# A change to a kernel

A Trainium2 kernel in raw Bass. Each change is traced through the code before it is run; then its result is given, and at the end why.

## The inputs

From the reference program:

~~~python
D_MODEL = 2048
BATCH = 1
SEQ = 256
DEPTH = 2
N_MIXERS = 2
N_LAYERS_A = (DEPTH + 1) // 2
N_LAYERS_B = DEPTH // 2
DSA_PATTERNS = ((128, 1), (512, 4), (2048, 16))
DSA_GROUPS = len(DSA_PATTERNS)
DSA_HEADS = 16
DSA_HEAD_DIM = 128
DSA_WIDTH = DSA_HEADS * DSA_HEAD_DIM
DSA_BLOCK = 128
DSA_IN = 3 * DSA_GROUPS * DSA_WIDTH + DSA_WIDTH
MLA_HEADS = 16
MLA_Q_RANK = 512
MLA_KV_RANK = 512
MLA_NOPE = 128
MLA_ROPE = 64
MLA_V = 128
MLA_WIDTH = MLA_HEADS * MLA_V
MLA_IN = MLA_Q_RANK + MLA_KV_RANK + MLA_ROPE + MLA_WIDTH
MLA_QBLOCK = 128
ROPE_THETA = 10000.0
RMS_EPS = 1e-6
LN_EPS = 1e-5
DEEPNORM_ALPHA = (2 * DEPTH) ** 0.25
DEEPNORM_BETA = (8 * DEPTH) ** -0.25
CHUNK = 64
EPS = 1e-6
NEG = -1e30
CONV_K = 4
HD_A = 128
W_A = D_MODEL // 2
H_A = W_A // HD_A
LOOKBACK = 8
BAND = (LOOKBACK + 1) * CHUNK
REL_MAX = 256
H_B = 4
W_B = D_MODEL // 2
HD_B = W_B // H_B
FORGET_BIAS = 3.0
W_C = D_MODEL // 2
N_BLK_C = 8
BLK_C = W_C // N_BLK_C
C_RG = 8.0
HD_D = 128
def setup_inputs(seed=0):
    out = dict(first_inputs(seed))
    for name, value in second_inputs(seed + 1).items():
        if name != "x":
            out[name + "_2"] = value
    return out
def setup_inputs(seed=0):
    import zlib
    import numpy as np
    out = dict(_drawn_inputs(seed))
    spreads = {}
    factors = {'mla_q_norm': 8.0,
     'mla_kv_norm': 8.0,
     'ev_qn_gain_2': 8.0,
     'ev_kn_gain_2': 8.0,
     'ev_rel_bias_2': 4.734,
     'od_conv_c_b_2': 4.293,
     'od_gate_b_2': 6.961,
     'od_onorm_2': 3.558}
    for name, (base, spread) in spreads.items():
        noise = np.random.default_rng([zlib.crc32(name.encode()), seed]).standard_normal(out[name].shape)
        drawn = base * np.exp(spread * noise) if base else spread * noise
        out[name] = jnp.asarray(drawn.astype(out[name].dtype))
    for name, factor in factors.items():
        out[name] = (out[name] * factor).astype(out[name].dtype)
    return out
~~~

## The kernel

This version passes the check below. Parts that the changes do not touch are left out, as marked.

~~~python
from contextlib import ExitStack
import math
import numpy as np
import concourse.bass as bass
import concourse.mybir as mybir
F32 = mybir.dt.float32
F32R = mybir.dt.float32r
I32 = mybir.dt.int32
ALU = mybir.AluOpType
ACT = mybir.ActivationFunctionType
AX = mybir.AxisListType
P = 128
D = 2048
S = 256
TB = S // P
# ... lines 16 to 22 left out
LN_EPS = 1e-5
# ... lines 24 to 41 left out
    def up(self, name):
        assert self.names[self.n % len(self.names)] == name, (name, self.names[self.n % len(self.names)])
        self.n += 1
        return self.sem, 1
    def at(self, turn, name):
        return self.sem, turn * len(self.names) + self.place[name] + 1
# ... lines 48 to 107 left out
def row(v, n):
    return bass.AP(v.tensor, v.offset, [[0, P], [1, n]])
def flat(v):
    return v.rearrange("p a b -> p (a b)")
def build_program(nc, a, out, layers=(0, 1, 2, 3)):
    assert tuple(layers) == (0, 1, 2, 3)
    ctx = ExitStack()
    with ctx:
        def sb(name, shape, dt=F32):
            return ctx.enter_context(nc.sbuf_tensor(name, shape, dt))
        def marks(name, names):
            return Marks(ctx.enter_context(nc.semaphore(name)), names)
        def sem(name):
            return ctx.enter_context(nc.semaphore(name))
        raw = sb("raw", [P, 4, 4, N])
        whi = sb("whi", [P, 4, 2, N], F32R)
        wlo = sb("wlo", [P, 4, 2, N], F32R)
        xx = sb("xx", [P, 2, KT, S], F32R)
        xh, xl = xx[:, 0], xx[:, 1]
        x = sb("x", [P, TB, D])
        y = sb("y", [P, TB, D])
        ident = sb("ident", [P, P])
        ones = sb("ones", [P, P])
        nhalf = sb("nhalf", [P, 64])
        small = sb("small", [P, 256])
        stats = sb("stats", [P, TB, 4, 6])
        mv = sb("mv", [P, TB, 2])
        rstd = sb("rstd", [P, TB])
        hrstd = sb("hrstd", [P, TB])
        vec = sb("vec", [P, 256])
        cosb = sb("cosb", [P, TB, 64])
        sinb = sb("sinb", [P, TB, 64])
        WORK = 19200
        work = sb("work", [P, WORK])
        ps = ctx.enter_context(nc.psum_tensor("ps", [P, 8, N], F32))
        class Carve:
            def __init__(self, at=0):
                self.at = at
            def __call__(self, *shape):
                n = int(np.prod(shape))
                ap = work[:, self.at:self.at + n]
                self.at += n
                assert self.at <= WORK, self.at
                if len(shape) > 1:
                    names = "abcd"[:len(shape)]
                    ap = ap.rearrange(f"p ({' '.join(names)}) -> p {' '.join(names)}", **dict(zip(names, shape)))
                return ap
        raw_in = [sem(f"raw_in{j}") for j in range(4)]
        hi_done, lo_done, half_done = sem("hi_done"), sem("lo_done"), sem("half_done")
        x_in = [sem(f"x_in{q}") for q in range(4)]
        x_out = [sem(f"x_out{q}") for q in range(5)]
        vec_in, tab_in = sem("vec_in"), [sem("pos_in"), sem("inv_in")]
        ln_in, l2_in, l3_in = [sem("lng_in"), sem("lnb_in")], [sem("relb_in"), sem("ifb_in")], \
            [sem("gw_in"), sem("alog_in"), sem("dtb_in"), sem("onorm_in")]
        const = marks("const", "zero ident ones nhalf")
        setup_d = marks("setup_d", "zero vec")
        setup_p = marks("setup_p", "vec")
        rope_d = marks("rope_d", "pos ang*2 k0 k1 r*3 lim rc gt sub end")
        rope_a, rope_p = marks("rope_a", "raw tab"), marks("rope_p", "tab")
        m0_g = marks("m0_g", "iota zero band*7")
        m0_d = marks("m0_d", "bits0 low0 high0 bits1 low1 high1")
# ... lines 169 to 175 stand in the diff
        hd_p = marks("hd_p", "sc tp pv")
        hd_d = marks("hd_d", "mx nb rden fin")
        hd_a = marks("hd_a", "exp pt")
        e0_a, s0_d = marks("e0_a", "out*8"), marks("s0_d", "sum*6")
        p0_a = marks("p0_a", "vb z")
        p0_d = marks("p0_d", "t0 r0 t1 r1 t2 r2 t3 r3 t4 r4 t5 r5 z")
        p0_g = marks("p0_g", "cos*6")
        m1_g = marks("m1_g", "zero pad low high")
        la_a = marks("la_a", "out0 rows out2 tab sq*4")
        la_d = marks("la_d", "rows t k ms norm")
        la_g, la_p = marks("la_g", "pow"), marks("la_p", "tab")
        g1_a, g1_d = marks("g1_a", "half tanh"), marks("g1_d", "gate")
        ct_p, ct_a, ct_d = marks("ct_p", "t"), marks("ct_a", "hi"), marks("ct_d", "lo")
        e1_a = marks("e1_a", "out*4")
        p1_d = marks("p1_d", "t r")
        c2_d = marks("c2_d", "gq copy bias0 bias1")
        c2_g = marks("c2_g", "zero low high ones sel one")
        e2_a, e2_d = marks("e2_a", "q v tanh"), marks("e2_d", "gate")
        p2_a, p2_g, p2_p = marks("p2_a", "v sq copy*2"), marks("p2_g", "pow"), marks("p2_p", "turn*2")
        p2_d = marks("p2_d", "hb sum mean norm")
        mg_a = marks("mg_a", "rows read exp ln e")
        mg_d = marks("mg_d", "rows bias neg min relu lf rli rlf scan diff max e acol ecol")
        mg_p = marks("mg_p", "cols rli rlf acol ecol")
        va_g = marks("va_g", "one")
        e4_a = marks("e4_a", "q v o")
        p4_a, p4_p = marks("p4_a", "v copy*2 exp*2"), marks("p4_p", "turn*2 r sc pv")
        p4_d = marks("p4_d", "gate sel w*2 cols st den neg abs floor two rden fin")
        c3_g = marks("c3_g", "zero incl one strict upone upper row col rone")
        c3_d = marks("c3_d", "neg min relu sp sp1 sp2 sp4 gb xor b0 l0 b1 l1 b2 l2 b3 l3 b4 l4 b5 l5 b6 l6 diag")
        c3_a = marks("c3_a", "exp ln")
        dg_a = marks("dg_a", "rows read tanh al exp ln")
        dg_d = marks("dg_d", "rows beta dt neg min relu sp gg rg dec*2 dcol")
        dg_p = marks("dg_p", "cols rg dcol")
        x3_a, qk3_a, v3_a = marks("x3_a", "x"), marks("qk3_a", "qk"), marks("v3_a", "v")
        z3_a, z3_d = marks("z3_a", "tanh"), marks("z3_d", "z mul")
        rg_a = [marks(f"rg_a{i}", "cp c0 gate A asq th sqrt end") for i in range(2)]
        rg_p = [marks(f"rg_p{i}", "turn g st") for i in range(2)]
        rg_d = [marks(f"rg_d{i}", "c1 c2 conv X tw in scan") for i in range(2)]
        rg_g = [marks(f"rg_g{i}", "pad") for i in range(2)]
        dl_a = [marks(f"dl_a{i}", "cp0 cp1 q0 k0 cp2 v0 thq thk sq thv ex st mt0 mt1 m1 mt2 m2 mt3 m3 mt4 m4 mt5 m5 mt6 osq")
                for i in range(2)]
        dl_g = [marks(f"dl_g{i}", "pad pow diag opow") for i in range(2)]
        dl_p = [marks(f"dl_p{i}", "turn*3 ss r vt kk qk tr mt z1 t1 z2 d1 t2 z3 d2 t3 z4 d3 t4 z5 d4 t5 z6 d5 t6 u0 a10 u1 o")
                for i in range(2)]
        dl_d = [marks(f"dl_d{i}", "q1 q2 qc k1 k2 kc sq v1 v2 sk vc eps sv td e rb c2 rq u ad0 ad1 tq m "
                      "z1 z2 z3 z4 z5 z6 u0 a10 u1 od osum omean on fin") for i in range(2)]
        class L0:
            c = Carve()
            h = c(10, TB, HALF)
            t1, t2 = c(2, S), c(2, S)
            cosr, sinr = t1, t2
            qk = c(6, 2, S)
            vb = c(3, TB, HALF)
            zs = c(TB, HALF)
            sm, pt, mask = c(9 * P), c(9 * P), c(9 * P)
            c.at = 14592 + 1152
            cosa, sina = c(S), c(S)
            inv, pos = c(96), c(TB)
            ang, kk, r, rc, m = c(TB, 96), c(TB, 96), c(TB, 96), c(TB, 96), c(TB, 96)
            m0 = mask[:, 0:3 * P].rearrange("p (g k) -> p g k", g=3)
            m1 = mask[:, 3 * P:].rearrange("p (g k) -> p g k", g=3)
            iota = flat(t1)[:, 0:S].bitcast(I32)
            bits = flat(t2)[:, 0:S].bitcast(I32)
            w, w_out = a["dsa_w_in"][0], a["dsa_w_out"][0]
            BLOCKS = [(0, 0), (0, 1), (1, 0), (1, 1), (2, 0), (2, 1), (0, 2), (1, 2), (2, 2), (3, 0)]
        class L1:
# ... lines 242 to 254 left out
            squares = flat(qt[1]).rearrange("p (t n) -> p t n", t=TB)
# ... lines 256 to 283 left out
        class Lane:
            def __init__(self, c, i):
# ... lines 286 to 298 left out
                self.tanh = [flat(self.E)[:, 0:2 * S], flat(self.TRN)[:, 0:2 * S], flat(self.TRN)[:, 2 * S:]]
# ... lines 300 to 306 left out
        class L3:
# ... lines 308 to 325 left out
            rlow = flat(lane[1].E)[:, S:2 * S]
            rg, rone = flat(lane[1].E)[:, 0:S], flat(lane[1].TRN)[:, 0:S]
            w, w_out = a["od_w_in_2"][0], a["od_w_out_2"][0]
        LNC = Carve(WORK - 2 * D)
        ln_gain, ln_bias = LNC(D), LNC(D)
# ... lines 331 to 341 left out
        places, at = {}, 0
# ... lines 343 to 349 left out
        tokens = [slice(tb * P, (tb + 1) * P) for tb in range(TB)]
        def head_scales(h):
            return [small[:, 16 + 8 * (h % 4) + 2 * i:18 + 8 * (h % 4) + 2 * i] for i in range(4)]
        def x_there(layer, g):
            if layer == 0:
                return x_in[g // 2], 16
            return ln_d.at(layer - 1, f"x{g}") if layer < 3 else add_d.at(2, f"add{(0, 1, 2, 4)[g // 2]}")
# ... lines 357 to 369 left out
        def block_half(v):
            return flat(v).rearrange("p (t n) -> p t n", n=HALF)
# ... lines 372 to 378 left out
        def whole_half(v, n):
            return v[:, :, 0:n] if n > FEW else flat(v)[:, 0:8 * n].rearrange("p (t n) -> p t n", t=8)
        def low_at(n):
            return max(n, 32)
        def few_high(h, n):
            return flat(whi[:, h % 4])[:, 0:16 * low_at(n)].rearrange("p (t n) -> p t n", t=8)[:, :, 0:n]
        def few_low(h, n):
            return flat(whi[:, h % 4])[:, 0:16 * low_at(n)].rearrange("p (t n) -> p t n", t=8)[:, :, low_at(n):low_at(n) + n]
        def few_both(h, n):
            return flat(whi[:, h % 4])[:, 0:16 * low_at(n)].rearrange("p (t n) -> p t n", t=8)[:, :, 0:low_at(n) + n]
# ... lines 389 to 474 left out
        def tensor(pe):
# ... lines 476 to 496 left out
            def block_by_rows(side, bank, wait_x):
                for u in range(2):
                    if wait_x:
                        pe.wait_ge(*xt_d.at(4 * u + 3, "lo"))
                    for s in range(2):
# ... lines 502 to 504 left out
                        for t in range(4):
                            k = 8 * u + 4 * s + t
                            for c in range(2):
                                cols = slice(c * P, (c + 1) * P)
# ... lines 509 to 1053 left out
        def scalar(act):
# ... lines 1055 to 1125 left out
            def first_slab(layer):
                def normalise(q, tb):
                    v = x[:, tb, q * N:(q + 1) * N]
                    return act.activation(v, v, ACT.Identity, bias=hrstd[:, tb:tb + 1], scale=rstd[:, tb:tb + 1])
                act.wait_ge(*st_d.at(layer - 1, "h"))
                normalise(1, 0)
                turn_x(layer, (0,))
                normalise(1, 1).then_inc(*ln_a.up("q0"))
                normalise(2, 0)
                normalise(2, 1).then_inc(*ln_a.up("q1"))
                normalise(3, 0)
                turn_x(layer, (1,))
                normalise(3, 1).then_inc(*ln_a.up("q2"))
# ... lines 1139 to 1171 left out
            def scaled(dst, src):
                for tb in range(TB):
                    m = act.activation(dst(tb), src(tb), ACT.Copy, scale=rstd[:, tb:tb + 1])
                return m
# ... lines 1176 to 1184 left out
            def tables():
                yield from turns(6)
                act.wait_ge(*rope_d.at(0, "end"))
                for tb in range(TB):
                    for hf in range(2):
                        sg = 1.0 if hf == 0 else -1.0
                        o = slice(hf * 64, hf * 64 + 64)
                        act.activation(L0.cosr[:, tb, o], L0.rc[:, tb, 0:64], ACT.Sin)
                        act.activation(L0.sinr[:, tb, o], L0.r[:, tb, 0:64], ACT.Sin, scale=sg)
                        o = slice(hf * 32, hf * 32 + 32)
# ... lines 1195 to 1296 left out
            for slab in range(4):
                project(side, then=turning_c if slab == 3 else None)
                act.wait_ge(half_done, half[0])
                gate(slab, ps[:, 2 * (slab % 2):2 * (slab % 2) + 2, :], slice(slab * N, (slab + 1) * N), L1.scratch)
# ... lines 1301 to 1346 left out
            def gate_vectors():
                act.wait_ge(*mg_p.at(0, "cols"))
                act.wait_ge(*rms_d.at(0, "half"))
                scaled(lambda tb: L2.gif[:, tb], lambda tb: ps[:, 7, 8 * tb:8 * tb + 8]).then_inc(*mg_a.up("read"))
# ... lines 1351 to 1382 left out
            for pair in range(4):
# ... lines 1384 to 1390 left out
                scaled(lambda tb: L2.hqk[:, :, tb], lambda tb: ps[:, tb, :].rearrange("p (b c) -> p b c", b=2)) \
# ... lines 1392 to 1394 left out
                scaled(lambda tb: L2.hv[:, tb], lambda tb: ps[:, 2 + tb, 0:HALF]).then_inc(*e2_a.up("v"))
# ... lines 1396 to 1404 left out
            for s in range(2):
# ... lines 1406 to 1409 left out
                gate(4 + s, ps[:, 2 * s:2 * s + 2, :], slice(1024 + s * N, 1024 + (s + 1) * N), L2.scratch, hrstd)
            run(side)
            for head in range(4):
# ... lines 1413 to 1417 left out
                scaled(lambda tb: L2.mqk[:, tb], lambda tb: ps[:, tb, :]).then_inc(*e4_a.up("q"))
# ... lines 1419 to 1422 left out
                scaled(lambda tb: L2.hvo[:, tb, 0:256], lambda tb: ps[:, 2 + tb, 0:256]).then_inc(*e4_a.up("v"))
# ... lines 1424 to 1428 left out
            def lru(pair):
# ... lines 1430 to 1465 left out
                act.activation(flat(v.L), flat(v.L), ACT.Sqrt).then_inc(*rg_a[i].up("sqrt"))
# ... lines 1467 to 1471 left out
            def delta(pair):
# ... lines 1473 to 1494 left out
                for step, kind, out_, in_ in ((10, "q", v.tanh[0], v.QT), (16, "k", v.tanh[1], v.KT), (24, "v", v.tanh[2], v.VT)):
                    if kind == "v":
                        yield from to(23)
                        act.wait_ge(*dd.at(r, "sk"))
                        act.activation(flat(v.M), flat(v.QT), ACT.Square, scale=0.5)
                        act.activation(flat(v.Mt), flat(v.KT), ACT.Square, scale=0.5).then_inc(*da.up("sq"))
                    yield from to(step)
                    act.wait_ge(*dd.at(r, kind + "c"))
                    act.activation(out_, flat(in_), ACT.Tanh, scale=0.5).then_inc(*da.up("th" + kind))
# ... lines 1504 to 1516 left out
                act.copy(flat(v.Mt), ps[:, b, :]).then_inc(*da.up("mt0"))
                for l in range(1, 7):
                    yield from to(56 + 6 * l)
                    act.wait_ge(*dp.at(r, f"t{l}"))
                    act.copy(flat(v.Mt), ps[:, b, :]).then_inc(*da.up(f"mt{l}"))
                    if l < 6:
                        yield from to(58 + 6 * l)
                        act.wait_ge(*dp.at(r, f"d{l}"))
                        act.copy(flat(v.M), ps[:, b + 1, :]).then_inc(*da.up(f"m{l}"))
# ... lines 1526 to 1529 left out
            def delta_gates():
# ... lines 1531 to 1533 left out
                scaled(lambda tb: L3.ab[:, tb], lambda tb: ps[:, Q + 1, 16 * tb:16 * tb + 16]).then_inc(*dg_a.up("read"))
# ... lines 1535 to 1554 left out
            def arrived_x(half, b):
                scaled(lambda tb: L3.hx[:, 2 * half:2 * half + 2, tb],
                       lambda tb: ps[:, b + tb, :].rearrange("p (b c) -> p b c", b=2)).then_inc(*x3_a.up("x"))
            def arrived_qk(pair, b):
# ... lines 1559 to 1561 left out
                scaled(lambda tb: v.staged[:, 0:2, tb], lambda tb: ps[:, b + tb, :].rearrange("p (b c) -> p b c", b=2)) \
                    .then_inc(*qk3_a.up("qk"))
            def arrived_v(half, b):
                for i in range(2):
                    if half:
                        act.wait_ge(*dl_p[i].at(0, "vt"))
                    m = scaled(lambda tb: L3.lane[i].staged[:, 2, tb], lambda tb: ps[:, b + tb, i * HALF:(i + 1) * HALF])
# ... lines 1569 to 1579 left out
                act.wait_ge(half_done, half[0])
                arrived(which, 2 * (n % 2))
            last_product(3, side, fine=True)
        def vector(dve):
            half = [0]
            def split(h):
                if h >= 2 * len(widths):
                    return
                dve.wait_ge(hi_done, h + 1)
                n = widths[h // 2]
                hi = whi[:, h % 4, :, 0:n] if n > FEW else few_high(h, n)
                dve.tensor_tensor(wlo[:, h % 4, :, 0:n] if n > FEW else few_low(h, n),
                                  whole_half(raw[:, h // 2 % 4, 2 * (h % 2):2 * (h % 2) + 2], n),
                                  hi.bitcast(F32), ALU.subtract).then_inc(lo_done, 1)
            def unit(side, fine=False, then=None):
                for s in range(2):
                    split(half[0] + AHEAD)
                    for _ in range(3 if fine else 1):
                        next(side, None)
                    half[0] += 1
                    if s == 1 and then is not None:
                        then()
                    next(side, None)
            def few_columns(side, between=None):
                for s in range(2):
                    split(half[0] + AHEAD)
                    for _ in range(4):
                        next(side, None)
                    half[0] += 1
                    if s == 0 and between is not None:
                        between()
            def project(side, fine=False, then=None):
                for j in range(4):
                    unit(side, fine, then and then(j))
            def turn_x(layer, groups=range(8)):
                for g in groups:
                    dve.wait_ge(*xt_a.at(8 * layer + g, "hi"))
                    if layer < 2:
                        m = dve.tensor_tensor(xl[:, 2 * g:2 * g + 2, :], ps[:, 4 + g % 4, :].rearrange("p (l t) -> p l t", l=2),
                                              xh[:, 2 * g:2 * g + 2, :].bitcast(F32), ALU.subtract)
                    else:
                        for l in range(2):
                            k = 2 * g + l
                            m = dve.scalar_tensor_tensor(out=xl[:, k, :], in0=ps[:, 4 + g % 4, l * S:(l + 1) * S],
                                                         scalar=vcol(GAINS[layer], 1, k), in1=xh[:, k, :].bitcast(F32),
                                                         op0=ALU.mult, op1=ALU.subtract)
                    m.then_inc(*xt_d.up("lo"))
            def turning_x(layer):
                def then(j):
                    return (lambda: turn_x(layer, (2 * j, 2 * j + 1))) if j < 3 else None
                return then
            def turn_y(layer, i):
                place, bank = y_place(layer, i)
                dve.wait_ge(*yt_a.at(8 * layer + i, "hi"))
                dve.tensor_tensor(xl[:, 2 * place:2 * place + 2, :], ps[:, bank, :].rearrange("p (l t) -> p l t", l=2),
                                  xh[:, 2 * place:2 * place + 2, :].bitcast(F32), ALU.subtract).then_inc(*yt_d.up("lo"))
            def turning_y(layer):
                def then(j):
                    def turn():
                        for i in (2 * j, 2 * j + 1):
                            if i < EARLY[layer]:
                                turn_y(layer, i)
                    return turn
                return then
            def last_product(layer, side, alpha, fine=False):
                def more():
                    for i in range(EARLY[layer], 6):
                        turn_y(layer, i)
                def late():
                    run(side)
                    for i in (6, 7):
                        turn_y(layer, i)
                def add(q):
                    b = out_bank(q)
                    c = slice(q * N, (q + 1) * N)
                    dve.wait_ge(half_done, half[0])
                    dve.scalar_tensor_tensor(out=x[:, :, c], in0=x[:, :, c], scalar=alpha, in1=ps[:, b:b + 2, :],
                                             op0=ALU.mult, op1=ALU.add).then_inc(*add_d.up(f"add{q}"))
                    if alpha != 1.0:
                        dve.wait_ge(*add_d.at(layer, f"add{q}"))
                        for tb in range(TB):
                            m = dve.bn_stats(stats[:, tb, q], x[:, tb, c])
                def last_add():
                    c = slice(3 * N, D)
                    for tb in range(TB):
                        if tb == 0 and layer != 2:
                            dve.wait_ge(*out_p.at(min(layer, 2), "half"))
                        else:
                            dve.wait_ge(half_done, half[0])
                        dve.scalar_tensor_tensor(out=x[:, tb, c], in0=x[:, tb, c], scalar=alpha, in1=ps[:, out_bank(3) + tb, :],
# ... lines 1670 to 1678 stand in the diff
                add(2)
                if layer == 2:
                    project(nothing, fine, turning_x(3))
                    last_add()
                    return
                for j in range(3):
                    unit(nothing, fine)
                split(half[0] + AHEAD)
                half[0] += 2
                last_add()
            def first_slab(layer):
                turn = layer - 1
                def columns(g):
                    return slice(g * S, (g + 1) * S)
                def centred(g):
                    for tb in range(TB):
                        v = x[:, tb, columns(g)]
                        m = dve.scalar_tensor_tensor(out=v, in0=v, scalar=mv[:, tb, 0:1], in1=ln_gain[:, columns(g)],
                                                     op0=ALU.subtract, op1=ALU.mult)
                    m.then_inc(*ln_d.up(f"g{g}"))
                def scaled(g):
                    dve.wait_ge(*ln_d.at(turn, f"g{g}"))
                    for tb in range(TB):
                        v = x[:, tb, columns(g)]
                        m = dve.scalar_tensor_tensor(out=v, in0=v, scalar=rstd[:, tb:tb + 1], in1=ln_bias[:, columns(g)],
                                                     op0=ALU.mult, op1=ALU.add)
                    m.then_inc(*ln_d.up(f"x{g}"))
                def gain_and_bias(g):
                    v = x[:, :, columns(g)]
                    dve.wait_ge(*ln_a.at(turn, f"q{g // 2 - 1}"))
# ... lines 1709 to 1720 stand in the diff
                dve.wait_ge(*ln_g.at(turn, "pow"))
                dve.scalar_tensor_tensor(out=hrstd[:, :], in0=mv[:, :, 0], scalar=-1.0, in1=rstd[:, :],
                                         op0=ALU.mult, op1=ALU.mult).then_inc(*st_d.up("h"))
                scaled(0)
                centred(1)
                turn_x(layer, (0,))
                scaled(1)
                gain_and_bias(2)
                split(half[0] + AHEAD - 1)
                turn_x(layer, (1,))
                for g in range(8):
                    split(half[0] + AHEAD)
                    half[0] += 1
                    if g < 5:
                        gain_and_bias(g + 3)
                    if g < 6:
                        turn_x(layer, (g + 2,))
            def attend(h, parts, scale, fin, gap, last):
                mx, nb, den, rden = head_scales(h)
                dve.wait_ge(*hd_p.at(h, "sc"))
                if h:
                    dve.wait_ge(*hd_p.at(h - 1, "tp"))
                for tb, (s_, m_, w_) in enumerate(parts):
                    m = dve.tensor_tensor_reduce(w_, s_, m_, 1.0, LOWEST, ALU.add, ALU.max, mx[:, tb:tb + 1])
                m.then_inc(*hd_d.up("mx"))
                dve.wait_ge(*hd_d.at(h, "mx"))
                dve.tensor_scalar(nb, mx, -scale, None, ALU.mult).then_inc(*hd_d.up("nb"))
                dve.wait_ge(*hd_a.at(h, "exp"))
                dve.reciprocal(rden, den).then_inc(*hd_d.up("rden"))
                yield from turns(gap)
                yield
                dve.wait_ge(*hd_p.at(h, "pv"))
                dve.wait_ge(*hd_d.at(h, "rden"))
                fin(rden).then_inc(*hd_d.up("fin"))
                if last:
                    yield
            def gate(turn, c, scratch):
                dve.wait_ge(*g1_a.at(turn, "tanh"))
                dve.scalar_tensor_tensor(out=y[:, :, c], in0=scratch, scalar=1.0, in1=y[:, :, c],
                                         op0=ALU.add, op1=ALU.mult).then_inc(*g1_d.up("gate"))
            def squares(layer):
                yield from turns(6)
                dve.wait_ge(*rms_a.at(layer - 2, "sq"))
                dve.tensor_scalar(rstd[:, :], small[:, 0:2], 1.0 / D, EPS, ALU.mult, ALU.add).then_inc(*rms_d.up("mean"))
                dve.wait_ge(*rms_g.at(layer - 2, "pow"))
                dve.tensor_scalar(hrstd[:, :], rstd[:, :], 0.5, None, ALU.mult).then_inc(*rms_d.up("half"))
            def tables():
                yield from turns(6)
                dve.wait_ge(*setup_p.at(0, "vec"))
                dve.tensor_copy(vec[:, :], ps[:, 7, 0:2 * P]).then_inc(*setup_d.up("vec"))
                dve.wait_ge(tab_in[0], 16)
                dve.tensor_copy(L0.pos, small[:, 8:8 + TB].bitcast(I32)).then_inc(*rope_d.up("pos"))
                dve.wait_ge(tab_in[1], 16)
                dve.wait_ge(*rope_d.at(0, "pos"))
                for tb in range(TB):
                    dve.tensor_scalar(L0.ang[:, tb], L0.inv, L0.pos[:, tb:tb + 1], None, ALU.mult).then_inc(*rope_d.up(f"ang{tb}"))
                two_pi = 2 * math.pi
                c1 = 6.28125
                c2 = float(np.float32(math.floor((two_pi - c1) * 2.0 ** 22) / 2.0 ** 22))
                magic = 1.5 * 2.0 ** 23
                dve.wait_ge(*rope_d.at(0, "ang1"))
                dve.tensor_scalar(L0.kk, L0.ang, 1 / two_pi, magic, ALU.mult, ALU.add).then_inc(*rope_d.up("k0"))
                dve.wait_ge(*rope_d.at(0, "k0"))
                dve.tensor_scalar(L0.kk, L0.kk, magic, None, ALU.subtract).then_inc(*rope_d.up("k1"))
                for i, cc in enumerate((c1, c2, two_pi - c1 - c2)):
                    dve.wait_ge(*rope_d.at(0, f"r{i - 1}" if i else "k1"))
                    dve.scalar_tensor_tensor(out=L0.r, in0=L0.kk, scalar=-cc, in1=L0.r if i else L0.ang,
                                             op0=ALU.mult, op1=ALU.add).then_inc(*rope_d.up(f"r{i}"))
                lim = 3.1415925
                dve.wait_ge(*rope_d.at(0, "r2"))
                dve.tensor_scalar(L0.r, L0.r, lim, -lim, ALU.min, ALU.max).then_inc(*rope_d.up("lim"))
# ... lines 1792 to 1802 left out
            def rope0(pair):
                for n in range(6):
# ... lines 1805 to 1813 left out
                    for a_, b_ in ((slice(0, 64), slice(64, P)), (slice(64, P), slice(0, 64))):
# ... lines 1815 to 1864 left out
            def norms():
# ... lines 1866 to 1884 left out
                dve.wait_ge(*la_g.at(0, "pow"))
# ... lines 1886 to 1891 left out
            def attention1(quad):
# ... lines 1893 to 1895 left out
                for r in range(0, P, 32):
                    o = slice(r ^ 32, (r ^ 32) + 32)
# ... lines 1898 to 1920 left out
            def turning_c(s):
                def turn():
                    for g in range(2):
                        dve.wait_ge(*ct_a.at(2 * s + g, "hi"))
                        for l in range(2):
                            k = 4 * s + 2 * g + l
                            m = dve.scalar_tensor_tensor(out=xl[:, k, :], in0=ps[:, 4 + g, l * S:(l + 1) * S],
                                                         scalar=vcol(("mq", "mk")[s], 1, 2 * g + l), in1=xh[:, k, :].bitcast(F32),
                                                         op0=ALU.mult, op1=ALU.subtract)
# ... lines 1930 to 1936 left out
            for slab in range(4):
                project(side, then=turning_c if slab == 3 else None)
                gate(slab, slice(slab * N, (slab + 1) * N), L1.scratch)
# ... lines 1940 to 1953 left out
            def attention2(pair):
# ... lines 1955 to 1966 left out
                dve.wait_ge(*p2_g.at(pair, "pow"))
# ... lines 1968 to 1982 left out
            def gate_vectors():
# ... lines 1984 to 2003 left out
                dve.tensor_tensor_scan(L2.rb[0:4], L2.rone[0:4], L2.rlf[0:4], 0.0, ALU.mult, ALU.subtract).then_inc(*mg_d.up("scan"))
                dve.wait_ge(*mg_d.at(0, "scan"))
                dve.tensor_tensor(L2.ra[0:4], L2.rli[0:4], L2.rb[0:4], ALU.subtract).then_inc(*mg_d.up("diff"))
# ... lines 2007 to 2015 left out
            def mlstm(head):
                c = slice(1024 + head * 256, 1024 + (head + 1) * 256)
# ... lines 2018 to 2074 left out
            for pair in range(4):
# ... lines 2076 to 2079 left out
                c = slice(pair * HALF, (pair + 1) * HALF)
# ... lines 2081 to 2085 left out
            for s in range(2):
                project(side)
                gate(4 + s, slice(1024 + s * N, 1024 + (s + 1) * N), L2.scratch)
# ... lines 2089 to 2098 left out
            def lru(pair):
# ... lines 2100 to 2112 left out
                dve.scalar_tensor_tensor(out=flat(v.X), in0=flat(v.gt), scalar=1.0, in1=flat(v.xc),
# ... lines 2114 to 2116 left out
                dve.scalar_tensor_tensor(out=flat(v.L), in0=flat(v.A2), scalar=1.0, in1=flat(v.L),
# ... lines 2118 to 2120 left out
                dve.scalar_tensor_tensor(out=flat(v.X), in0=flat(v.X), scalar=0.5, in1=flat(v.L),
# ... lines 2122 to 2127 left out
            def delta(pair):
# ... lines 2129 to 2139 left out
                def silu(n):
# ... lines 2141 to 2143 left out
                    dve.scalar_tensor_tensor(out=flat(dst), in0=v.tanh[n], scalar=1.0, in1=flat(dst),
# ... lines 2145 to 2169 left out
                dve.wait_ge(*dg.at(r, "pow"))
# ... lines 2171 to 2207 left out
                dve.tensor_tensor(v.u[:, :, 1], v.u[:, :, 1], two(b + 1), ALU.subtract).then_inc(*dd.up("a10"))
# ... lines 2209 to 2222 left out
                dve.tensor_tensor(v.Z, v.Z, bc(sc[:, 28:32], 2, P), ALU.mult).then_inc(*dd.up("on"))
# ... lines 2224 to 2231 left out
            def delta_gates():
# ... lines 2233 to 2260 left out
                for tb in range(TB):
                    dve.tensor_tensor_scan(L3.rdec[0:8, tokens[tb]], L3.rone[0:8, tokens[tb]], L3.rg[0:8, tokens[tb]], 0.0,
                                           ALU.mult, ALU.subtract).then_inc(*dg_d.up(f"dec{tb}"))
# ... lines 2264 to 2285 left out
                    yield
                dve.wait_ge(*c3_d.at(0, "l6"))
                dve.tensor_tensor(L3.lev, L3.lev, bc(ident[:, :], 1, 7), ALU.add).then_inc(*c3_d.up("diag"))
                yield
            few_columns(nothing, lambda: turn_x(3, (6, 7)))
            dve.wait_ge(*dg_a.at(0, "rows"))
            dve.tensor_tensor(L3.rdec[0:16], L3.rdec[0:16], L3.rlow[0:16], ALU.add).then_inc(*dg_d.up("rows"))
            run(squares(3))
            def gated(n):
                b = 2 * (n % 2)
                c = slice(n * N, (n + 1) * N)
                dve.wait_ge(*z3_a.at(n, "tanh"))
                dve.scalar_tensor_tensor(out=L3.scratch, in0=L3.scratch, scalar=1.0, in1=ps[:, b:b + 2, :],
                                         op0=ALU.add, op1=ALU.mult).then_inc(*z3_d.up("z"))
                yield from turns(25 if n == 3 else 1)
                for i in range(2):
                    dve.wait_ge(*(rg_a[i].at(n, "end") if n < 2 else dl_d[i].at(n - 2, "fin")))
                dve.wait_ge(*z3_d.at(n, "z"))
                for tb in range(TB):
                    yield
                    m = dve.scalar_tensor_tensor(out=y[:, tb, c], in0=L3.scratch[:, tb], scalar=hrstd[:, tb:tb + 1],
                                                 in1=y[:, tb, c], op0=ALU.mult, op1=ALU.mult)
                    yield
                m.then_inc(*z3_d.up("mul"))
            side = lanes(delta_gates, delta, lru, gated)
            for n in range(12):
                project(side, fine=True, then=turning_y(3) if n == 11 else None)
            last_product(3, side, 1.0, fine=True)
        def gpsimd(pool):
            def causal(m, w, base):
                return pool.affine_select(out=m, in_=m, compare_op=ALU.is_ge, fill=NEG, base=base,
                                          pattern=[[-1, w]], channel_multiplier=1)
            pool.memset(ident[:, :], 0.0).then_inc(*const.up("zero"))
            pool.wait_ge(*const.at(0, "zero"))
            pool.affine_select(out=ident[:, :], in_=ident[:, :], compare_op=ALU.not_equal, fill=1.0, base=0,
                               pattern=[[-1, P]], channel_multiplier=1).then_inc(*const.up("ident"))
            pool.memset(ones[:, :], 1.0).then_inc(*const.up("ones"))
            pool.memset(nhalf[:, :], -0.5).then_inc(*const.up("nhalf"))
            pool.iota(L0.iota, [[-1, S]], base=S, channel_multiplier=1).then_inc(*m0_g.up("iota"))
            pool.memset(L0.mask, 0.0).then_inc(*m0_g.up("zero"))
            pool.dma_start(small[:, 8:8 + TB].bitcast(I32), a["positions"][0].rearrange("(t p) -> p t", p=P),
                           allow_slow_non_contiguous=True).then_inc(tab_in[0], 16)
            pool.dma_start(L0.inv, row(a["inv_freq"], 96)).then_inc(tab_in[1], 16)
            pool.wait_ge(*m0_g.at(0, "zero"))
            pool.wait_ge(*m0_d.at(0, "high1"))
            for g in range(3):
                causal(L0.m0[:, g], P, 0).then_inc(*m0_g.up(f"band{2 * g}"))
                causal(L0.m1[:, g], S, P).then_inc(*m0_g.up(f"band{2 * g + 1}"))
            pool.wait_ge(*m0_g.at(0, "band1"))
            pool.affine_select(out=L0.m1[:, 0], in_=L0.m1[:, 0], compare_op=ALU.is_ge, fill=NEG, base=0,
                               pattern=[[1, S]], channel_multiplier=-1).then_inc(*m0_g.up("band6"))
            pool.wait_ge(*rope_a.at(0, "tab"))
            for pair in range(8):
                for n in range(6):
                    pool.wait_ge(*s0_d.at(pair, f"sum{n}"))
                    if n:
                        pool.wait_ge(*p0_d.at(pair, f"r{n - 1}"))
                    elif pair:
                        pool.wait_ge(*p0_d.at(pair - 1, "r5"))
                    pool.tensor_tensor(L0.t1, L0.h[:, n], bc(L0.cosa, 1, 2), ALU.mult).then_inc(*p0_g.up(f"cos{n}"))
            def layer_norm(layer, last_head):
# ... lines 2347 to 2354 stand in the diff
            pool.memset(L1.kpt[0], 0.0)
            pool.memset(L1.kpt[1], 0.0).then_inc(*m1_g.up("pad"))
            pool.wait_ge(*m1_g.at(0, "zero"))
            causal(L1.mask[:, 0:P], P, 0).then_inc(*m1_g.up("low"))
            causal(L1.mask[:, P:], S, P).then_inc(*m1_g.up("high"))
            pool.wait_ge(*la_d.at(0, "ms"))
            pool.tensor_tensor(small[:, 4:8], small[:, 4:8], nhalf[:, 0:4], ALU.pow).then_inc(*la_g.up("pow"))
            layer_norm(1, 31)
            pool.wait_ge(*ln_d.at(1, "x7"))
            rbias = a["ev_rel_bias_2"]
            pool.dma_start(L2.braw, bass.AP(rbias.tensor, rbias.offset + 1, [[1, P], [rbias.shape[2], 8], [1, 3 * P]])) \
                .then_inc(l2_in[0], 16)
            pool.dma_start(L2.ifb, row(a["ev_if_bias_2"], 8)).then_inc(l2_in[1], 16)
            pool.memset(L2.maskt, 0.0).then_inc(*c2_g.up("zero"))
            pool.wait_ge(*c2_g.at(0, "zero"))
            for o, name in ((0, "low"), (2 * P, "high")):
                pool.affine_select(out=L2.maskt[:, o:o + P], in_=L2.maskt[:, o:o + P], compare_op=ALU.is_ge, fill=NEG, base=0,
                                   pattern=[[1, P]], channel_multiplier=-1).then_inc(*c2_g.up(name))
            pool.memset(L2.sel[0:4], 1.0).then_inc(*c2_g.up("ones"))
            pool.wait_ge(*c2_g.at(0, "ones"))
            pool.affine_select(out=L2.sel[0:4], in_=L2.sel[0:4], compare_op=ALU.is_equal, fill=0.0, base=0,
                               pattern=[[-1, 4], [0, P]], channel_multiplier=1).then_inc(*c2_g.up("sel"))
            pool.memset(L2.rone[0:4], 1.0).then_inc(*c2_g.up("one"))
            pool.wait_ge(*rms_d.at(0, "mean"))
            pool.tensor_tensor(rstd[:, :], rstd[:, :], nhalf[:, 0:TB], ALU.pow).then_inc(*rms_g.up("pow"))
            for pair in range(4):
                pool.wait_ge(*p2_d.at(pair, "mean"))
                pool.tensor_tensor(small[:, 56:64], small[:, 56:64], nhalf[:, 0:8], ALU.pow).then_inc(*p2_g.up("pow"))
            pool.wait_ge(*hd_d.at(39, "fin"))
            pool.memset(L2.va[:, :, 256:], 1.0).then_inc(*va_g.up("one"))
            pool.wait_ge(*add_d.at(2, "add4"))
            pool.dma_start(L3.gw, a["od_gate_w_2"][0].rearrange("n c d -> c n d")).then_inc(l3_in[0], 16)
            pool.dma_start(L3.alog, row(a["od_a_log_2"], 8)).then_inc(l3_in[1], 16)
            pool.dma_start(L3.dtb, row(a["od_dt_bias_2"], 8)).then_inc(l3_in[2], 16)
            pool.dma_start(L3.onorm, row(a["od_onorm_2"], P)).then_inc(l3_in[3], 16)
            pool.memset(L3.mincl, 0.0).then_inc(*c3_g.up("zero"))
            pool.wait_ge(*c3_g.at(0, "zero"))
            causal(L3.mincl, P, 0).then_inc(*c3_g.up("incl"))
            for m, sign, names in ((L3.strict, 1, ("one", "strict")), (L3.upper, -1, ("upone", "upper"))):
                pool.memset(m, -1.0).then_inc(*c3_g.up(names[0]))
                pool.wait_ge(*c3_g.at(0, names[0]))
                pool.affine_select(out=m, in_=m, compare_op=ALU.is_gt, fill=0.0, base=0,
                                   pattern=[[-sign, P]], channel_multiplier=sign).then_inc(*c3_g.up(names[1]))
            pool.iota(L3.ia, [[0, P]], base=0, channel_multiplier=1).then_inc(*c3_g.up("row"))
            pool.iota(L3.ib, [[1, P]], base=0, channel_multiplier=0).then_inc(*c3_g.up("col"))
            pool.memset(L3.rone[0:8], 1.0).then_inc(*c3_g.up("rone"))
            pool.wait_ge(*rms_d.at(1, "mean"))
            pool.tensor_tensor(rstd[:, :], rstd[:, :], nhalf[:, 0:TB], ALU.pow).then_inc(*rms_g.up("pow"))
            def lru(pair):
                i, r = pair % 2, pair // 2
                v = L3.lane[i]
                if r:
                    pool.wait_ge(*rg_a[i].at(0, "end"))
                elif i:
                    pool.wait_ge(*c3_d.at(0, "diag"))
                pool.memset(v.cp[:, :, 0:L3.PAD], 0.0).then_inc(*rg_g[i].up("pad"))
                yield from wide_steps(i)(32)
            def delta(pair):
                i, r = pair % 2, pair // 2
                v, sc = L3.lane[i], L3.lane[i].sc
                dd, dg = dl_d[i], dl_g[i]
# ... lines 2416 to 2420 left out
                pool.tensor_tensor(sc[:, 0:8], sc[:, 0:8], nhalf[:, 0:8], ALU.pow).then_inc(*dg.up("pow"))
# ... lines 2422 to 2427 left out
                pool.tensor_tensor(sc[:, 28:32], sc[:, 28:32], nhalf[:, 0:4], ALU.pow).then_inc(*dg.up("opow"))
# ... lines 2429 to 2464 left out
~~~

## The check

Each version is built for the chip and then run in the instruction-level simulator with its race detector on. The run must end, and the outputs must be finite and agree with the reference within bounds. A version can fail by a data race, a semaphore race, a deadlock, NaN or inf, wrong values, a read of memory that it has not written, or a refusal by the build. The simulator fills memory that was never written with NaN and refuses most reads of bytes that still belong to an earlier tile.

## Change 1, to the kernel above

~~~diff
--- before.py
+++ after.py
@@ -169,7 +169,7 @@
         xt_p, xt_a, xt_d = marks("xt_p", "t"), marks("xt_a", "hi"), marks("xt_d", "lo")
         yt_p, yt_a, yt_d = marks("yt_p", "t"), marks("yt_a", "hi"), marks("yt_d", "lo")
         add_d, out_p = marks("add_d", "add*5"), marks("out_p", "half")
-        st_d = marks("st_d", "stats aggr var h")
+        st_d = marks("st_d", "stats0 aggr0 stats1 aggr1 h")
         ln_g, ln_a, ln_d = marks("ln_g", "pow"), marks("ln_a", "q*3"), \
             marks("ln_d", "g0 x0 g1 x1 g2 x2 g3 x3 g4 x4 g5 x5 g6 x6 g7 x7")
         rms_a, rms_g, rms_d = marks("rms_a", "sq"), marks("rms_g", "pow"), marks("rms_d", "mean half")
@@ -1670,9 +1670,9 @@
                                                  op0=ALU.mult, op1=ALU.add).then_inc(*add_d.up(f"add{3 + tb}"))
                         if alpha != 1.0:
                             dve.wait_ge(*add_d.at(layer, f"add{3 + tb}"))
-                            m = dve.bn_stats(stats[:, tb, 3], x[:, tb, c])
-                    if alpha != 1.0:
-                        m.then_inc(*st_d.up("stats"))
+                            dve.bn_stats(stats[:, tb, 3], x[:, tb, c]).then_inc(*st_d.up(f"stats{tb}"))
+                            dve.wait_ge(*st_d.at(layer, f"stats{tb}"))
+                            dve.bn_aggr(mv[:, tb, :], flat(stats[:, tb])).then_inc(*st_d.up(f"aggr{tb}"))
                 for u in range(8):
                     unit(side, fine, {0: more, 4: late, 6: lambda: add(0), 7: lambda: add(1)}.get(u))
                 project(nothing, fine)
@@ -1709,12 +1709,7 @@
                     dve.tensor_tensor(v, v, bc(ln_gain[:, columns(g)], 1, TB), ALU.mult).then_inc(*ln_d.up(f"g{g}"))
                     dve.wait_ge(*ln_d.at(turn, f"g{g}"))
                     dve.tensor_tensor(v, v, bc(ln_bias[:, columns(g)], 1, TB), ALU.add).then_inc(*ln_d.up(f"x{g}"))
-                dve.wait_ge(*st_d.at(turn, "stats"))
-                for tb in range(TB):
-                    m = dve.bn_aggr(mv[:, tb, :], flat(stats[:, tb]))
-                m.then_inc(*st_d.up("aggr"))
-                dve.wait_ge(*st_d.at(turn, "aggr"))
-                dve.tensor_scalar(rstd[:, :], mv[:, :, 1], LN_EPS, None, ALU.add).then_inc(*st_d.up("var"))
+                dve.wait_ge(*st_d.at(turn, "aggr1"))
                 for load in ln_in:
                     dve.wait_ge(load, 16 * layer)
                 centred(0)
@@ -2347,8 +2342,8 @@
                 pool.wait_ge(*hd_d.at(last_head, "fin"))
                 pool.dma_start(ln_gain, row(a["ln_g"][layer], D)).then_inc(ln_in[0], 16)
                 pool.dma_start(ln_bias, row(a["ln_b"][layer], D)).then_inc(ln_in[1], 16)
-                pool.wait_ge(*st_d.at(layer, "var"))
-                pool.tensor_tensor(rstd[:, :], rstd[:, :], nhalf[:, 0:TB], ALU.pow).then_inc(*ln_g.up("pow"))
+                pool.wait_ge(*st_d.at(layer, "aggr1"))
+                pool.tensor_scalar(rstd[:, :], mv[:, :, 1], LN_EPS, -0.5, ALU.add, ALU.pow).then_inc(*ln_g.up("pow"))
             layer_norm(0, 15)
             pool.wait_ge(*ln_d.at(0, "x7"))
             pool.memset(L1.mask, 0.0).then_inc(*m1_g.up("zero"))
~~~

### Trace

1. The hunks in order.
   - Hunk 1: `st_d` goes from `"stats aggr var h"` to `"stats0 aggr0 stats1 aggr1 h"`, that is, from four increments per turn to five.
   - Hunk 2, `last_add`: each `tb` now has `bn_stats` into `stats[:, tb, 3]` with mark `stats{tb}`, a wait on it, then `bn_aggr` into `mv[:, tb, :]` with mark `aggr{tb}`. The joint `stats` mark goes.
   - Hunk 3, `first_slab` on DVE: the `stats` wait, both `bn_aggr`, the `aggr` mark and wait, and the `tensor_scalar` into `rstd` with mark `var` go. A wait on `aggr1` stands in their place.
   - Hunk 4, `layer_norm` on Pool: the wait on `var` becomes one on `aggr1`. The in-place `tensor_tensor` pow on `rstd` becomes a `tensor_scalar` from `mv[:, :, 1]` to `rstd` with add and pow.

2. Mark order. `up` asserts that names arrive in list order, and `at` gives `turn * 5 + place + 1`. Turn 0 traces stats0=1, aggr0=2, stats1=3, aggr1=4 in `last_add`, then h=5 in `first_slab(1)`. Turn 1 gives 6, 7, 8, 9 and 10. The calls in `last_add` that mark are guarded by `if alpha != 1.0`. Layer 3 passes alpha 1.0, as `last_product(3, side, 1.0, fine=True)` shows. The layer 2 call is left out, but `x_there` reads `add_d.at(2, ...)` for layer 3 instead of `ln_d`, and only `layer_norm(0, 15)` and `layer_norm(1, 31)` are printed. Layers 0 and 1 therefore take the marks, as the old four names did.

3. Do all waits carry surviving names? The printed users are `st_d.at(layer, f"stats{tb}")`, two on `aggr1`, and ACT's `st_d.at(layer - 1, "h")`. For layer 1 ACT now waits for 5, and for layer 2 for 10, both computed by `at`. No printed line uses `var`, `stats` or `aggr` any longer. All increments come from DVE, in a chain, so no other increment can satisfy a wait early.

4. Does `bn_aggr` for tb=0 see all four groups? It reads `flat(stats[:, 0])`, 24 values. Groups 0, 1 and 2 are written by `m = dve.bn_stats(stats[:, tb, q], x[:, tb, c])` in `add(0)`, `add(1)` and `add(2)`; `add(2)` precedes `last_add()`. These have no increment of their own. The Trainium skill warns that a Vector read after write without a semaphore can be stale, and that a held instruction aside, nothing but a wait makes it safe. Here `dve.wait_ge(*st_d.at(layer, f"stats{tb}"))` waits for completion of a later instruction on a strict FIFO datapath whose next operation starts after the pipe drains, so the earlier statistics are finished too. For tb=1, group 3 is its own `bn_stats` and `stats1` covers it. This closes.

5. Does splitting the aggregation stall anything? At tb=0 DVE waits for `out_p` half, adds, waits for `add3`, does statistics, waits for `stats0`, aggregates, then at tb=1 waits for `half_done`. The new waits are on DVE instructions just issued, so none depends on PE, ACT or Pool. No cycle arises there.

6. Overwriting `mv` and `stats`. Turn 1 rewrites `mv[:, 0, :]` earlier than before, in `last_add` of layer 1. The earlier DVE readers are `centred` and the `hrstd` operation, and in `gain_and_bias` DVE has since waited on later `ln_d` marks of its own, which cover them. A new reader exists: Pool's `tensor_scalar` of turn 0. Could that still be reading? DVE executed `dve.wait_ge(*ln_g.at(turn, "pow"))` in `first_slab(1)`, long before layer 1's `last_add`. ACT's printed `normalise` takes `hrstd` and `rstd`, not `mv`. Closed.

7. Pool's read of `mv`. It waits for 4 at turn 0 and 9 at turn 1. Aggr1 is counted after aggr0 on the same engine, with a wait between them in the stream, so both token blocks have landed. The next increment, h, cannot fire before Pool's pow. DVE's `centred(0)` reads `mv` at the same time, and two reads do not conflict.

8. Overwriting `rstd`. DVE's write used to stand between its own earlier reads and Pool's. Can Pool now overwrite `rstd` of turn 0 while ACT or DVE still reads it? Readers are ACT's `normalise`, up to mark `q2`, and DVE's `hrstd` operation, `scaled(0)` and `scaled(1)`. Pool runs `pool.wait_ge(*ln_d.at(0, "x7"))` before `layer_norm(1, 31)`. Mark x7 comes from `gain_and_bias(7)`, which waits for `ln_a` q2 (7 // 2 - 1 = 2), and the `hrstd` operation and both `scaled` calls precede it on DVE. All readers are done. At turn 0 Pool is the first printed writer. Later, `squares(2)` writes `rstd` on DVE after it has waited for the turn 1 pow.

9. Who reads the new `rstd`? DVE makes `hrstd` after the `ln_g` wait, and `scaled(0)` follows that. ACT waits for h, which is counted after `hrstd` is complete and so after pow. `centred(0)` now follows the `aggr1` wait, which covers its pointer scalar `mv[:, tb, 0:1]`.

10. Is the new Pool instruction legal? Input `mv[:, :, 1]` is [128, 2], step 8 bytes; output `rstd[:, :]` is [128, 2]; both are fp32 in SBUF, so the ban on Pool access to PSUM is not met. The argument order matches DVE's `tensor_scalar(out, in, s1, s2, op0, op1)`. Pool already runs `ALU.pow` in a `tensor_tensor`. The Trainium skill does not say whether a Pool `tensor_scalar` takes pow as second operation with an immediate exponent; nothing printed refuses it, and some doubt remains. The value is (var + 1e-5) ** -0.5, as before, with a nonnegative variance. Each partition feeds only itself, so the Q7 cores exchange nothing.

11. Is the `nhalf` ordering lost? The new instruction no longer reads `nhalf`; other Pool uses keep it, unchanged in stream order. Nothing else hangs on the removed block: the `ln_in` waits stay before `centred(0)`.

12. Weighing. No race, stale read, miscount or cycle was found. The riskiest new access is Pool's direct read of `mv` and write of `rstd`, closed by `pool.wait_ge(*st_d.at(layer, "aggr1"))` on one side and the `ln_d` x7 and `ln_g` pow waits on the other. What is left is the legality of the fused add and pow on Pool. The forecast is a pass.

Verdict before the run: it passes the check (chance of passing: 85 in 100).

### Result

The version was refused by the build.

~~~text
AssertionError: tensor_scalar on nc.gpsimd: op0=add and op1=pow must each be one of bypass, add, subtract, mult, max, min, is_equal, is_gt, is_ge, is_le, is_lt, the Pool engine's TENSOR_SCALAR op set (neuron-cc: NCC_IXCG966 "Instruction engine check failed (Pool)"; a bit-vector op pair is a Vector-engine-only form there, NCC_IBIR766). not_equal and the bit-vector ops run on nc.vector.tensor_scalar; divide, pow, mod and abs_max on neither engine's tensor_scalar
  line 2436, in build_program: @block.gpsimd
  line 2438, in _: gpsimd(eng)
  line 2347, in gpsimd: layer_norm(0, 15)
  line 2346, in layer_norm: pool.tensor_scalar(rstd[:, :], mv[:, :, 1], LN_EPS, -0.5, ALU.add, ALU.pow).then_inc(*ln_g.up("pow"))
~~~

## Trying a fix

The message refuses `tensor_scalar` on `nc.gpsimd` because `op1=pow` is not in the Pool engine's TENSOR_SCALAR set; `op0=add` is. Line 2347, `layer_norm(0, 15)`, reaches line 2346, where the change fused `ALU.add, ALU.pow`. The old code added `LN_EPS` on DVE and took the power on Pool by `tensor_tensor` with `nhalf`. Step 10 left exactly this legality open. The repair can keep the add and the pow on Pool but split them: a `tensor_scalar` with add alone, then the old `tensor_tensor` pow. The second reads `rstd` written by the first, so a mark and a wait must separate them, and `ln_g` needs a name for it. Moving the add back to DVE would also do, but would restore the step that the change removed. No other printed Pool `tensor_scalar` exists.

~~~diff
--- before.py
+++ after.py
@@ -171,5 +171,5 @@
         add_d, out_p = marks("add_d", "add*5"), marks("out_p", "half")
         st_d = marks("st_d", "stats0 aggr0 stats1 aggr1 h")
-        ln_g, ln_a, ln_d = marks("ln_g", "pow"), marks("ln_a", "q*3"), \
+        ln_g, ln_a, ln_d = marks("ln_g", "var pow"), marks("ln_a", "q*3"), \
             marks("ln_d", "g0 x0 g1 x1 g2 x2 g3 x3 g4 x4 g5 x5 g6 x6 g7 x7")
         rms_a, rms_g, rms_d = marks("rms_a", "sq"), marks("rms_g", "pow"), marks("rms_d", "mean half")
@@ -2344,5 +2344,7 @@
                 pool.dma_start(ln_bias, row(a["ln_b"][layer], D)).then_inc(ln_in[1], 16)
                 pool.wait_ge(*st_d.at(layer, "aggr1"))
-                pool.tensor_scalar(rstd[:, :], mv[:, :, 1], LN_EPS, -0.5, ALU.add, ALU.pow).then_inc(*ln_g.up("pow"))
+                pool.tensor_scalar(rstd[:, :], mv[:, :, 1], LN_EPS, None, ALU.add).then_inc(*ln_g.up("var"))
+                pool.wait_ge(*ln_g.at(layer, "var"))
+                pool.tensor_tensor(rstd[:, :], rstd[:, :], nhalf[:, 0:TB], ALU.pow).then_inc(*ln_g.up("pow"))
             layer_norm(0, 15)
             pool.wait_ge(*ln_d.at(0, "x7"))
~~~

Add is in the permitted set, and Pool already runs the pow as `tensor_tensor`. The `var` wait orders the read of `rstd`. `ln_g` now counts 1, 2 and then 3, 4; DVE's wait uses `at`, so it becomes 2 and 4, and `var` of turn 1 follows both increments counted at turn 0. No space is added. The remaining risks are a left-out fixed use of `ln_g`, the single-operation form on Pool, and a fault hidden by the refusal. Chance of passing: 91 in 100.

The patched version passed the check.

The run confirms that add is accepted alone on Pool, that pow is accepted as a `tensor_tensor`, and that the two-mark count of `ln_g` holds; the patched version was not run on a chip. The patch cures the fault for the check. It gives up the one-instruction fusion, but keeps the per-`tb` aggregation and the epsilon add off DVE. Whether the `var` wait is needed was not tested by itself. The printed code shows no other place to mend.

## Why change 1 failed

A `tensor_scalar` on Pool may hold only operations of that instruction's own set on that engine, and the power is outside it. The rule comes from the build's message, which adds that the Vector engine's `tensor_scalar` lacks the power too. The kernel before the change kept to it by adding `LN_EPS` in a DVE `tensor_scalar` and raising to the power in a Pool `tensor_tensor` with `nhalf` as exponent.

On a chip. The build refuses this version, so no program exists and nothing reaches a chip.

The trace in hindsight. Step 10 went wrong. It reached the right line and raised the right question, then let "nothing printed refuses it" stand as near-acceptance and support step 12. It also leaned on "Pool already runs `ALU.pow` in a `tensor_tensor`", which says nothing about another instruction.

The printed code held a hint, though not the rule. Each printed power is a Pool `tensor_tensor` against the constant tile `nhalf`, preceded in `squares` by a separate DVE `tensor_scalar` that adds `EPS`. A tile filled with -0.5 would have little point if an immediate exponent were allowed. The patched version returns to that form for the power.

Step 4 has two faults: by the Trainium skill's page on VectorE, a DRAIN is no data-visibility fence, and one intervening DVE instruction also removes the stale read, so it is false that, held instructions aside, nothing but a wait makes it safe. Its conclusion rests better on the wait on the last `bn_stats`. The semaphore counts in steps 2, 3 and 7 recount correctly: five marks per turn.

To carry over. When a change fuses two instructions into one `tensor_scalar`, check each operation against the set allowed for that instruction on that engine; `pow` in a Pool `tensor_tensor` does not make it legal in a `tensor_scalar`.
